# A change to a kernel

A Trainium2 kernel in raw Bass. Each change is traced through the code before it is run; then its result is given, and at the end why.

## The inputs

From the reference program:

~~~python
D_MODEL = 1024
BATCH = 1
SEQ = 512
DEPTH = 1
MEM_LEN = 256
HEAD_DIM = 64
CONV_CH = D_MODEL // 4
ATTN_HEADS = (3 * D_MODEL // 4) // HEAD_DIM
ATTN_WIDTH = ATTN_HEADS * HEAD_DIM
MIX_WIDTH = CONV_CH + ATTN_WIDTH
IN_WIDTH = 2 * CONV_CH + 3 * ATTN_WIDTH
CONV_KERNEL = 31
DILATED_BRANCHES = ((128, 1), (512, 4), (2048, 16))
ROPE_THETA = 10000.0
MEM_HEADS = 4
MEM_HEAD_DIM = D_MODEL // MEM_HEADS
N_GROUPS = 4
EXPERTS_PER_GROUP = 8
N_EXPERTS = N_GROUPS * EXPERTS_PER_GROUP
TOP_K = 2
EXPERT_FF = D_MODEL // 2
DISPATCH_BLOCK = 256
NORM_EPS = 1e-6
LN_EPS = 1e-5
N_HEADS_ATTN = 8
D_ATTN = N_HEADS_ATTN * HEAD_DIM
Q_BLOCK = 128
D_SSM = D_MODEL // 2
SSM_GROUP = 16
N_SSM_GROUPS = D_SSM // SSM_GROUP
SSM_STATE = 64
DT_MIN = 1e-3
DT_MAX = 1e-1
N_EXPERT_GROUPS = 4
N_EXPERTS_2 = N_EXPERT_GROUPS * EXPERTS_PER_GROUP
D_EXPERT = D_MODEL // 4
D_IN_PROJ = 3 * D_ATTN + N_HEADS_ATTN + D_SSM + 2 * D_MODEL
EPS = 1e-6
NEG_INF = -1e30
_drawn_inputs = setup_inputs
def setup_inputs(seed=0):
    out = dict(first_inputs(seed))
    for name, value in second_inputs(seed + 1).items():
        if name != "x":
            out[name + "_2"] = value
    return out
def setup_inputs(seed=0):
    import zlib
    import numpy as np
    out = dict(_drawn_inputs(seed))
    spreads = {}
    factors = {'xattn_norm_g': 4.065,
     'mem_norm_g': 3.891,
     'b_router': 5.224,
     'norm_mix_g_2': 3.472,
     'q_norm_g_2': 8.0,
     'k_norm_g_2': 6.496,
     'ssm_A_re_2': 64.0,
     'ssm_B_re_2': 3.155,
     'ssm_B_im_2': 3.254,
     'b_router_group_2': 28.421,
     'b_router_expert_2': 17.942,
     'b_group': 3.398,
     'norm_ffn_g_2': 5.241}
    for name, (base, spread) in spreads.items():
        noise = np.random.default_rng([zlib.crc32(name.encode()), seed]).standard_normal(out[name].shape)
        drawn = base * np.exp(spread * noise) if base else spread * noise
        out[name] = __import__('jax').numpy.asarray(drawn.astype(out[name].dtype))
    for name, factor in factors.items():
        out[name] = (out[name] * factor).astype(out[name].dtype)
    return out
~~~

## The kernel

This version passes the check below. Parts that the changes do not touch are left out, as marked.

~~~python
import math
from contextlib import ExitStack
import numpy as np
import concourse.bass as bass
from concourse import mybir
P = 128
F32 = mybir.dt.float32
I32 = mybir.dt.int32
ACT = mybir.ActivationFunctionType
ALU = mybir.AluOpType
AX = mybir.AxisListType.X
D = 1024
SEQ = 512
T = SEQ // P
KD = D // P
# ... lines 16 to 19 left out
HEADS = 12
AW = 768
IN1 = 2816
MEM_HEADS = 4
NE = 32
NG = 4
# ... lines 26 to 32 stand in the diff
SS = 16
NU = 4
CH = 128
RING = 4
EXPERT_RING = 6
WORK = 12288
# ... lines 39 to 45 left out
for _name, _w in [
    ("mix_g", KD), ("xattn_g", KD), ("mem_g", KD), ("moe_g", KD), ("conv_out_g", 2), ("attn_out_g", 6),
    ("dw_b", 2), ("dw_w", 2 * TAPS), ("mix2_g", KD), ("ffn2_g", KD), ("qn_g", 1), ("kn_g", 1),
# ... lines 49 to 67 left out
def shared_semaphores():
# ... lines 69 to 83 left out
    for family, tags in (("sum", (("g1", 24), ("m4", 12), ("r3", 8), ("q5", 8), ("r5", 8), ("u", 4), ("glu", 4),
# ... lines 85 to 87 left out
        for tag, n in tags:
            shared[f"{tag}_{family}"] = (f"dense_{family}", base)
            base += n
    for what, n in (("gexp", 1), ("gshift", 1), ("hmid", 16), ("logits", T), ("onehot", 1), ("ranks", 1), ("slots", 1),
                    ("table", 1), ("vexp", 1), ("vshift", 1), ("comb", 2 * T)):
        shared[f"{what}9"] = (f"{what}6", n)
    shared["wr9_in"] = ("wr6_in", 32)
    for j in range(4):
        shared[f"yg9_{j}"] = (f"yg6_{j}", 32)
    for slot in range(RING):
        shared[f"w_landed1_{slot}"] = (f"w_landed0_{slot}", 16 * 16 // RING)
# ... lines 99 to 104 stand in the diff
        def sb(name, shape, dt=F32):
# ... lines 106 to 111 stand in the diff
            return sems[name]
        def wait(eng, name, count):
            eng.wait_ge(S(name), SHARED.get(name, (name, 0))[1] + count)
        ps = es.enter_context(nc.psum_tensor("ps", [P, 8, 512], F32))
        ring = sb("ring", [P, EXPERT_RING, KD * 512])
        spare = ring[:, RING:EXPERT_RING, :].rearrange("p a n -> p (a n)")
        x = sb("x", [P, T, D])
        hT = sb("hT", [P, KD, SEQ])
        xn = sb("xn", [P, T, D])
        work = sb("work", [P, WORK])
        cols = sb("cols", [P, NCOL])
        rows = sb("rows", [P, NROW])
        ident = sb("ident", [P, P])
        junk = sb("junk", [P, D])
        junk2 = spare[:, 0:D]
# ... lines 127 to 147 left out
        def end_stage(name, eng):
            stage_n[name] += 1
            eng.drain().then_inc(S("stage_done"), 1)
            wait(eng, "stage_done", 4 * stage_n[name])
# ... lines 152 to 172 left out
        for nm, c0 in (("q", 0), ("k", 512), ("v", 1024)):
# ... lines 174 to 182 left out
        for i, (nm, w, c0, c1) in enumerate(chunks):
# ... lines 184 to 186 left out
        def weight(nm):
            _, _, slot, kt, w = place[nm]
            return ring[:, slot, 0:kt * w].rearrange("p (k n) -> p k n", k=kt)
        def arrived(pe, nm):
            part, j, slot, _, _ = place[nm]
            wait(pe, f"w_landed{int(part)}_{slot}", 16 * (j // RING + 1))
        def load_part(sp, part):
            for i, (nm, w, c0, c1) in enumerate(chunks):
                if (i >= n_first) != part:
                    continue
                _, j, slot, _, _ = place[nm]
                if j >= RING:
                    wait(sp, f"w_used{int(part)}", j - RING + 1)
                sp.dma_start(weight(nm), w[:, c0:c1].rearrange("(k p) n -> p k n", p=P)).then_inc(
# ... lines 201 to 203 left out
        def norm_act(tag, src, width, tiles, dst, gain, at=0, eps=EPS):
# ... lines 205 to 209 left out
        def transposed_act(tag, dst, gain, n=KD):
            for k in range(0, n, 2):
                wait(nc.scalar, tag + "_turned", k + 1)
                nc.scalar.activation(dst(k), ps[:, k, 0:dst(k).shape[-1]], ACT.Identity, scale=gain(k))
        def norm_dve(tag, src, width, tiles, mid, dst, gain, at=0, eps=EPS):
# ... lines 215 to 223 left out
        def transposed_dve(tag, dst, gain, n=KD):
            for k in range(1, n, 2):
                wait(nc.vector, tag + "_turned", k + 1)
                nc.vector.tensor_scalar(dst(k), ps[:, k, 0:dst(k).shape[-1]], gain(k), None, ALU.mult)
        def norm_pool(tag, tiles, at=0):
# ... lines 229 to 231 left out
        def norm_pe(tag, mid, tiles, n=KD):
            for k in range(n):
# ... lines 234 to 237 left out
                last.then_inc(S(tag + "_turned"), 1)
# ... lines 239 to 246 left out
        def residual_pe(tag, src, names, part):
            for n, nm in enumerate(names):
                arrived(nc.tensor, nm)
                for t in range(T):
                    last = accumulate(ps[:, n * T + t, :],
                                      [(src(k)[:, t * P:t * P + P], weight(nm)[:, k, :]) for k in range(KD)])
                    last.then_inc(S(tag + "_sum"), 1)
                wait(nc.tensor, tag + "_sum", T * (n + 1))
                nc.tensor.sem_inc(S(f"w_used{part}"), 1)
        def residual_dve(tag):
            for n in range(2):
                for t in range(T):
                    wait(nc.vector, tag + "_sum", n * T + t + 1)
# ... lines 260 to 274 left out
        posf, ang, turns = xn[:, 1, 0:SEQ], xn[:, 1, SEQ:D], xn[:, 2, 0:SEQ]
# ... lines 276 to 281 left out
            def L(i):
                link("dve", dve, i)
# ... lines 284 to 294 left out
        def stage1_pe(pe):
# ... lines 296 to 298 left out
            for g in range(16 + 2):
                if g < 16:
# ... lines 301 to 307 left out
                    wv = weight(f"in{f // 4}")
# ... lines 309 to 311 left out
                    if g in (3, 7, 11, 15):
                        wait(pe, "g1_sum", g + 1)
                        pe.sem_inc(S("w_used0"), 1)
                f = g - 2 - QK0
                if f >= 0:
                    wait(pe, "raw_ready", f + 1)
                    if f >= 2:
                        wait(pe, "swap_used", f - 1)
# ... lines 320 to 323 left out
            for c, w in ((4, 512), (5, 256)):
# ... lines 325 to 332 left out
                pe.sem_inc(S("w_used0"), 1)
            wait(pe, "conv_done", 2)
            wait(pe, "swap_used", 12)
# ... lines 336 to 339 left out
            last.then_inc(S("conv_turned"), 1)
            end_stage("pe", pe)
        def stage1_act(act):
# ... lines 343 to 346 left out
            wait(act, "angles", 1)
            nc.scalar.activation(sin_t, sin_t, ACT.Sin)
            nc.scalar.activation(cos_t, cos_t, ACT.Sin).then_inc(S("sines"), 1)
            for g in range(24):
# ... lines 351 to 356 left out
                elif g < 16:
                    f = g - 4
                    if f >= 2:
                        wait(act, "rot_c_ready", f - 1)
                        wait(act, "swapped", f - 1)
                    if g == 4:
                        wait(act, "g1_out", 4)
                    nc.scalar.copy(raw(f), ps[:, g % 6, :]).then_inc(S("raw_ready"), 1)
                    wait(act, "raw_ready", f + 1)
                    act.sem_inc(S("g1_out"), 1)
                else:
                    t, c = (g - 16) % T, (g - 16) // T
                    w = 512 if c == 0 else 256
                    nc.scalar.copy(v1[:, t, c * 512:c * 512 + w], ps[:, g % 6, 0:w]).then_inc(S("g1_out"), 1)
            wait(act, "conv_turned", 1)
            nc.scalar.copy(ctok[:, 0:2, :], ps[:, 6, :].rearrange("p (t n) -> p t n", t=2))
            nc.scalar.copy(ctok[:, 2:4, :], ps[:, 7, :].rearrange("p (t n) -> p t n", t=2)).then_inc(S("ctok_in"), 1)
# ... lines 374 to 378 left out
            def L(i):
                link("dve", dve, i)
# ... lines 381 to 421 left out
                dve.scalar_tensor_tensor(rot_c(f), raw(f), scale, cos_t, ALU.mult, ALU.mult).then_inc(S("rot_c_ready"), 1)
# ... lines 423 to 438 left out
            dve.tensor_scalar(st[:, 32:36], st[:, 24:28], 1.0 / CONV, LN_EPS, ALU.mult, ALU.add).then_inc(S("ln_var"), 1)
# ... lines 440 to 447 left out
            dve.tensor_scalar(st[:, 32:36], st[:, 24:28], 1.0 / CONV, EPS, ALU.mult, ALU.add).then_inc(S("ln_var"), 1)
# ... lines 449 to 454 left out
        def stage1_pool(pool):
            norm_pool("n1", T)
            end_stage("pool", pool)
            for f in range(12):
                wait(pool, "rot_c_ready", f + 1)
                wait(pool, "swap_used", f + 1)
                if f < 6:
                    for hh in range(2):
                        r = slice(64 * hh, 64 * hh + 64)
                        nc.gpsimd.tensor_tensor(q1[r, 2 * f + hh, :], big2[r, f % 2, 0:512], big2[r, f % 2, 512:1024],
                                                ALU.add).then_inc(S("rotated"), 1)
                else:
                    nc.gpsimd.tensor_tensor(k1[:, f - 6, :], rot_c(f), rot_s(f), ALU.add).then_inc(S("rotated"), 1)
                wait(pool, "rotated", ROT(f))
            for i in range(2):
                wait(pool, "ln_var", i + 1)
                nc.gpsimd.tensor_tensor(st[:, 36:40], st[:, 32:36], halves[:, 0:T], ALU.pow).then_inc(S("ln_rstd"), 1)
# ... lines 472 to 565 left out
        def mem_pe(pe):
            norm_pe("n4", lambda t: memn[:, t, :], MT)
            end_stage("pe", pe)
            for c in range(2):
# ... lines 570 to 576 left out
                pe.sem_inc(S("w_used0"), 1)
            for c in range(2):
# ... lines 579 to 586 left out
                pe.sem_inc(S("w_used0"), 1)
            end_stage("pe", pe)
        def mem_act(act):
            wait(act, "zeros", 1)
            act.dma_start(ymid.rearrange("(r p) n -> p r n", p=P),
                          zeros.unsqueeze(1).to_broadcast([P, NBLK * SLOT // P, D])).then_inc(S("ymid_zeroed"), 16)
# ... lines 593 to 595 left out
            for g in range(12):
                wait(act, "m4_sum", g + 1)
                if g < 8:
                    nc.scalar.copy(kx[:, g, :], ps[:, g, 0:MEM]).then_inc(S("m4_out"), 1)
                else:
                    c, t = (g - 8) // 2, g % 2
                    nc.scalar.copy(vx[:, t, c * 512:c * 512 + 512], ps[:, g - 8, :]).then_inc(S("m4_out"), 1)
# ... lines 603 to 616 left out
        def xattn_pe(pe):
            norm_pe("n5", xn_tile, T)
            end_stage("pe", pe)
            for c in range(2):
# ... lines 621 to 626 left out
                pe.sem_inc(S("w_used0"), 1)
# ... lines 628 to 654 left out
        def xattn_act(act):
# ... lines 656 to 661 left out
            for i in range(NX + 1):
# ... lines 663 to 668 left out
                if i >= 1 and i % T == 0:
                    h = i // T - 1
                    for e in range(2):
                        wait(act, "x5_pv", 2 * h + e + 1)
                        nc.scalar.copy(hT[:, 2 * h + e, :], ps[:, 4 + e, :]).then_inc(S("x5_out"), 1)
            end_stage("act", act)
            end_stage("act", act)
        def xattn_dve(dve):
# ... lines 677 to 679 left out
            for i in range(NX + 1):
                if i < NX:
                    wait(dve, "x5_scores", i + 1)
                    dve.tensor_reduce(rden[:, i:i + 1], ps[:, i % 2, 0:MEM], AX, ALU.max).then_inc(S("x5_rmax"), 1)
# ... lines 684 to 705 left out
        wr = A6.take(KD, NG + NE)
        E12 = A6.take(T, 2, NE)
        both = A6.take(T, NE)
        lg = A6.take(T, NG + NE)
        tmp_e = A6.take(T, NE)
        tmp_f = A6.take(T, NE)
        tg = A6.take(T, 8 * NG)
        cnt = A6.take(8, NE)
        Gb = A6.take(8, NTAB + 1)
        Bb = A6.take(8, NTAB)
        Ab = A6.take(8, SLOT)
        be_f = A6.take(NTAB, NE)
        dests = A6.take(8, 4)
# ... lines 719 to 727 stand in the diff
        hmid = nc.dram_tensor("hmid", [SEQ, D], F32).ap()
        ymid = nc.dram_tensor("ymid", [NBLK * SLOT, D], F32).ap()
        def moe_route_pe(pe, m):
            norm_pe(f"n{m}", xn_tile, T)
            end_stage("pe", pe)
            wait(pe, f"wr{m}_in", 32)
            for t in range(T):
                last = accumulate(ps[:, t, 0:NG + NE], [(hT[:, k, t * P:t * P + P], wr[:, k, :]) for k in range(KD)])
                last.then_inc(S(f"logits{m}"), 1)
            wait(pe, f"onehot{m}", 1)
            for t in range(T):
                last = accumulate(ps[:, 4, t * NE:t * NE + NE],
                                  [(ones[:, :], both[:, u, :]) for u in range(t)] + [(tri[:, :], both[:, t, :])])
            accumulate(ps[:, 5, 0:NE], [(ones[:, :], both[:, u, :]) for u in range(T)]).then_inc(S(f"ranks{m}"), 1)
            wait(pe, f"slots{m}", 1)
            accumulate(ps[0:SLOT, 6, 0:NTAB], [(Ab[:, c, :], Bb[:, c, :]) for c in range(8)]).then_inc(S(f"table{m}"), 1)
            end_stage("pe", pe)
        def moe_route_act(act, m, gain):
            norm_act(f"n{m}", x_tile, D, T, hT_tile, gains(gain))
            wait(act, f"n{m}_xn", T)
            act.dma_start(hmid.rearrange("(t p) n -> p t n", p=P), xn[:, :, :]).then_inc(S(f"hmid{m}"), 16)
# ... lines 749 to 753 left out
            wait(act, f"hmid{m}", 16)
            end_stage("act", act)
        def moe_route_dve(dve, m, gain, bias):
            def L(i):
                link("dve", dve, i)
# ... lines 759 to 791 left out
            dve.sem_inc(S(f"vshift{m}"), 1)
# ... lines 793 to 815 left out
            L(dve.tensor_tensor(Gb[:, :, :], dests[:, :, 0:1].to_broadcast(sh(NTAB + 1)),
                                row("iota_blk").unsqueeze(1).to_broadcast(sh(NTAB + 1)), ALU.is_ge))
            L(dve.tensor_tensor(Bb[:, :, :], Gb[:, :, 0:NTAB], Gb[:, :, 1:NTAB + 1], ALU.subtract))
            L(dve.tensor_reduce(dests[:, :, 1:2], Gb[:, :, 1:NTAB + 1], AX, ALU.add))
            L(dve.scalar_tensor_tensor(dests[:, :, 2], dests[:, :, 1], -float(SLOT), dests[:, :, 0], ALU.mult, ALU.add))
            L(dve.tensor_tensor(Ab[:, :, :], dests[:, :, 2:3].to_broadcast(sh(SLOT)),
                                row("iota_slot").unsqueeze(1).to_broadcast(sh(SLOT)), ALU.is_equal))
# ... lines 823 to 826 left out
            bshape = [1, NTAB, NE]
            L(dve.tensor_scalar(Gb[0:1, 0, 0:NTAB], row("iota_blk")[0:1, 0:NTAB], 1.0 / SLOT, None, ALU.mult))
            L(dve.tensor_tensor(be_f[0:1, :, :], Gb[0:1, 0, 0:NTAB].unsqueeze(2).to_broadcast(bshape),
                                cnt[0:1, 2, :].unsqueeze(1).to_broadcast(bshape), ALU.is_ge))
            L(dve.tensor_reduce(Gb[0:1, 1, 0:NTAB].unsqueeze(2), be_f[0:1, :, :], AX, ALU.add))
# ... lines 832 to 837 stand in the diff
        def moe_route_pool(pool, m, wg, wre):
            pool.dma_start(wr[:, :, 0:NG], wg.rearrange("(k p) n -> p k n", p=P)).then_inc(S(f"wr{m}_in"), 16)
            pool.dma_start(wr[:, :, NG:NG + NE], wre.rearrange("(k p) n -> p k n", p=P)).then_inc(S(f"wr{m}_in"), 16)
# ... lines 841 to 922 stand in the diff
                                  ).then_inc(S(f"xT{m}_ready"), 1)
# ... lines 924 to 986 stand in the diff
                if j >= 4:
                    wait(pool, f"comb{m}", j - 3)
                pool.indirect_dma_start(out=yg(j), out_offset=None, in_=ymid,
                                        in_offset=bass.IndirectOffsetOnAxis(ap=dest_i[:, j:j + 1], axis=0)
                                        ).then_inc(S(f"yg{m}_{j % 4}"), 16)
            end_stage("pool", pool)
        def combine_dve(dve, m):
            for j in range(8):
                t = j // 2
                wait(dve, f"yg{m}_{j % 4}", 16 * (j // 4 + 1))
# ... lines 997 to 1027 left out
        def final_act(act):
            wait(act, "yfree", 1)
            act.dma_start(final_g, a["final_norm_g"].unsqueeze(0).to_broadcast([P, D])).then_inc(S("fg_in"), 16)
# ... lines 1031 to 1037 left out
        def final_dve(dve):
            dve.sem_inc(S("yfree"), 1)
            wait(dve, "nf_sumsq", T)
            dve.tensor_scalar(st[:, 8:12], st[:, 0:4], 1.0 / D, EPS, ALU.mult, ALU.add).then_inc(S("nf_var"), 1)
# ... lines 1042 to 1054 left out
        def s5_prep_pe(pe):
# ... lines 1056 to 1060 left out
            pe.sem_inc(S("w_used1"), 1)
            wait(pe, "wf_in", 16)
            accumulate(ps[0:H2, 4, :], [(wfv[:, k, :], hT[:, k, :]) for k in range(KD)]).then_inc(S("f_sum"), 1)
# ... lines 1064 to 1079 left out
        def s5_prep_dve(dve):
            def L(i):
                link("dve", dve, i)
# ... lines 1083 to 1086 left out
            dve.sem_inc(S("sp_ra"), 1)
            L(dve.tensor_tensor(sc[:, 2, :], ai, sc[:, 0, :], ALU.mult))
            sin_cos_dve(dve, sc[:, 2, :], sc[:, 4, :], sc[:, 5, :], sc[:, 6, :], True)
            dve.sem_inc(S("sp_ang"), 1)
# ... lines 1091 to 1096 left out
            turn = wk_(4096, SS, CH)
# ... lines 1098 to 1108 left out
            dve.sem_inc(S("sp_tab"), 1)
# ... lines 1110 to 1141 left out
        def s5_pe(pe):
            for q in range(NU):
                wait(pe, "s5_padded", q + 1)
# ... lines 1145 to 1151 left out
                wait(pe, "s5_mats", q + 1)
                for j in range(4):
                    n = 4 * q + j
                    if n >= 2:
                        wait(pe, "s5_in_read", n - 1)
# ... lines 1157 to 1159 left out
                    last.then_inc(S("s5_in"), 1)
# ... lines 1161 to 1167 left out
        def s5_act(act):
            for q in range(NU):
# ... lines 1170 to 1177 left out
                for c in range(2):
                    for j in range(4):
                        for h in range(2):
                            g = 2 * j + h
                            nc.scalar.activation(BP[:, 4 * c + j, g * 16:g * 16 + 16],
                                                 Bbar[:, c, (4 * q + j) * 16:(4 * q + j) * 16 + 16], ACT.Identity,
                                                 scale=col("half", h)).then_inc(S("s5_pad_steps"), 1)
                            nc.scalar.activation(CP[:, 4 * c + j, h * 64:h * 64 + 64], Cn[:, c, :], ACT.Identity,
                                                 scale=col("group_of", g)).then_inc(S("s5_pad_steps"), 1)
                wait(act, "s5_pad_steps", 32 * (q + 1))
                act.sem_inc(S("s5_padded"), 1)
# ... lines 1189 to 1191 left out
                for h in range(2):
                    nc.scalar.copy(BT[:, 4 * h:4 * h + 4, :], ps[:, h, :].rearrange("p (a b) -> p a b", a=4)).then_inc(
                        S("s5_mat_steps"), 1)
                    nc.scalar.copy(CT[:, 4 * h:4 * h + 4, :], ps[:, 2 + h, :].rearrange("p (a b) -> p a b", a=4)
                                   ).then_inc(S("s5_mat_steps"), 1)
                wait(act, "s5_mat_steps", 4 * (q + 1))
                act.sem_inc(S("s5_mats"), 1)
            end_stage("act", act)
        def s5_dve(dve):
            def L(i):
                link("dve", dve, i)
            v4 = lambda v: v.rearrange("p (c t) -> p c t", t=CH)
            k = 0
            for q in range(NU):
                if q:
                    wait(dve, "s5_y", q)
                for j in range(4):
# ... lines 1209 to 1212 left out
                    wait(dve, "s5_in", s + 1)
                    if k >= 2:
                        wait(dve, "s5_added", 2 * (k - 1))
                    pb = prod[k % 2]
                    for o, (l, r) in enumerate(((re, C), (im, Sn), (im, C), (re, Sn))):
                        ins = dve.tensor_tensor(v4(pb[o]), l, r, ALU.mult).then_inc(S("s5_prod"), 1)
                    wait(dve, "s5_prod", 4 * (k + 1))
                    dve.sem_inc(S("s5_in_read"), 1)
                    k += 1
                wait(dve, "s5_added", 2 * k)
# ... lines 1223 to 1241 left out
                for j in range(4):
# ... lines 1243 to 1245 left out
                    wait(dve, "s5_added", 2 * (k - 1))
# ... lines 1247 to 1249 left out
                        dve.tensor_tensor(v4(pb[o]), l, r, ALU.mult).then_inc(S("s5_prod"), 1)
# ... lines 1251 to 1294 left out
            def L(i):
                link("dve", dve, i)
# ... lines 1297 to 1319 left out
        def fox_in_pe(pe):
            for c, nm in enumerate(("q", "k", "v")):
# ... lines 1322 to 1329 left out
                pe.sem_inc(S("w_used1"), 1)
# ... lines 1331 to 1337 left out
        def fox_in_act(act):
# ... lines 1339 to 1343 left out
            for g in range(12):
                wait(act, "fox_sum", g + 1)
                if g < 8:
# ... lines 1347 to 1350 left out
                    nc.scalar.copy(qk[:, g, :], ps[:, g, :]).then_inc(S("fox_out"), 1)
                else:
                    nc.scalar.copy(v2[:, g - 8, :], ps[:, g - 8, :]).then_inc(S("fox_out"), 1)
# ... lines 1354 to 1363 left out
        def fox_place(eng, i):
            for h in range(2):
                r = slice(64 * h, 64 * h + 64)
                dst = q2[r, 2 * i + h, :] if i < 4 else k2[r, i - 4, :]
# ... lines 1368 to 1374 left out
            def L(i):
                link("dve", dve, i)
# ... lines 1377 to 1413 left out
        def fox_pe(pe):
            wait(pe, "causal_in", 16)
            for i in range(N2 + 2):
                if i < N2:
# ... lines 1418 to 1423 left out
                    nc.tensor.matmul(ps[:, i % 2, n - P:n], ident[:, :], causal, start=False, stop=True).then_inc(
# ... lines 1425 to 1497 left out
        def mix2_pe(pe):
            for f in range(KD):
                c, i = f // 4, f % 4
                for b, (nm, src, kt) in enumerate((("ga", hT, KD), ("gs", hT, KD), ("pa", oT, 4), ("ps", ysT, 4))):
# ... lines 1502 to 1508 left out
                    accumulate(ps[:, 4 * (f % 2) + b, :], [(weight(f"{nm}{c}")[:, k, i * P:i * P + P], src[:, k, :])
                                                           for k in range(kt)]).then_inc(S("mx_sum"), 1)
                if i == 3:
                    wait(pe, "mx_sum", 4 * (f + 1))
                    pe.sem_inc(S("w_used1"), 4)
# ... lines 1514 to 1548 left out
        def _(sp):
            sp.dma_start(x[:, :, :], a["x"][0].rearrange("(t p) n -> p t n", p=P)).then_inc(S("x_in"), 16)
            for dst, src in ((cols[:, :], a["cols"]), (rows[:, :], a["rows"].to_broadcast([P, NROW])),
                             (ident[:, :], a["ident"]), (mask1[:, :], a["mask1"]),
                             (tri[:, :], a["tri"]), (tokid[:, :], a["tokid"]),
                             (posi[:, :], a["positions"].unsqueeze(0).to_broadcast([P, SEQ]))):
                sp.dma_start(dst, src).then_inc(S("par_in"), 16)
            wait(sp, "stage_done", 4)
# ... lines 1557 to 1567 stand in the diff
        @block.tensor
        def _(pe):
            wait(pe, "par_in", 16 * 7)
            stage1_pe(pe)
            attn1_pe(pe)
            mem_pe(pe)
            mix_pe(pe)
            residual_pe("r3", lambda k: hT[:, k, :], ["w_out0", "w_out1"], 0)
# ... lines 1576 to 1582 stand in the diff
            end_stage("pe", pe)
            s5_prep_pe(pe)
            s5_pe(pe)
            glu_pe(pe)
            fox_in_pe(pe)
# ... lines 1588 to 1594 stand in the diff
            stage1_act(act)
            act.dma_start(memx, a["mem"][0].rearrange("(t p) n -> p t n", p=P)).then_inc(S("mem_in"), 16)
            attn1_act(act)
            mem_act(act)
            norm_act("nm", o1, AW, T, lambda k: hT[:, k, :], mix_gain)
            end_stage("act", act)
# ... lines 1601 to 1607 stand in the diff
            s5_act(act)
            glu_act(act)
            fox_in_act(act)
# ... lines 1611 to 1617 stand in the diff
            stage1_dve(dve)
            attn1_dve(dve)
            mem_dve(dve)
            norm_dve("nm", o1, AW, T, o1, lambda k: hT[:, k, :], mix_gain)
            end_stage("dve", dve)
            residual_dve("r3")
# ... lines 1624 to 1630 stand in the diff
            s5_dve(dve)
            glu_dve(dve)
            fox_in_dve(dve)
# ... lines 1634 to 1640 stand in the diff
        def _(pool):
            nc.gpsimd.memset(ones[:, :], 1.0)
            stage1_pool(pool)
            end_stage("pool", pool)
            mem_pool(pool)
            norm_pool("nm", T)
# ... lines 1647 to 1740 left out
~~~

## The check

Each version is built for the chip and then run in the instruction-level simulator with its race detector on. The run must end, and the outputs must be finite and agree with the reference within bounds. A version can fail by a data race, a semaphore race, a deadlock, NaN or inf, wrong values, a read of memory that it has not written, or a refusal by the build. The simulator fills memory that was never written with NaN and refuses most reads of bytes that still belong to an earlier tile.

## Change 1, to the kernel above

~~~diff
--- before.py
+++ after.py
@@ -26,7 +26,7 @@
 EG = NE // NG
 SLOT = 64
 NBLK = 48
-NTAB = NBLK + 2
+NTAB = NBLK + 4
 FF1 = 512
 FF2 = 256
 H2 = 8
@@ -99,6 +99,21 @@
     shared["w_used1"] = ("w_used0", 16)
     return shared
 SHARED = shared_semaphores()
+def recycled_semaphores():
+    names = [f"{a}6{b}" for a in ("h", "xT", "hT", "silu", "tokcol", "y", "up", "down")
+             for b in {"h": ("_sum", "_ready", "_turned"), "xT": ("_turned", "_ready"), "hT": ("_ready",),
+                       "silu": ("",), "tokcol": ("",), "up": ("_0", "_1"),
+                       "down": ("_0", "_1"),
+                       "y": ("_ready", "_sum0", "_sum1", "_store0", "_store1", "_store2", "_store3")}[a]]
+    taken = {name.replace("6", "9"): name for name in names}
+    later = ("up9_2", "up9_3", "down9_2", "down9_3", "y9_sum2", "y9_sum3", "s5_added", "s5_in", "s5_in_read",
+             "s5_mat_steps", "s5_mats", "s5_pad_steps", "s5_padded", "s5_prod")
+    earlier = ("raw_ready", "rot_c_ready", "swapped", "swap_used", "rotated", "conv_tap", "conv_turned", "conv_done",
+               "ln_var", "ln_rstd", "ln_sig", "ln_done", "angles", "sines")
+    assert len(later) == len(earlier)
+    taken.update(zip(later, earlier))
+    return taken
+RECYCLED = recycled_semaphores()
 def build(nc, a, out):
     es = ExitStack()
     with es:
@@ -106,6 +121,7 @@
             return es.enter_context(nc.sbuf_tensor(name, shape, dt))
         sems = {}
         def S(name):
+            name = RECYCLED.get(name, name)
             name = SHARED.get(name, (name, 0))[0]
             if name not in sems:
                 sems[name] = es.enter_context(nc.semaphore(name))
@@ -719,9 +735,9 @@
         gates = sb("gates", [P, 8])
         dest_i = sb("dest_i", [P, 8], I32)
         rowtok = sb("rowtok", [SLOT, NTAB], I32)
-        tokcol = sb("tokcol", [SLOT, 2], I32)
+        tokcol = sb("tokcol", [SLOT, 4], I32)
         blk_e = sb("blk_e", [1, NTAB + 2], I32)
-        n_blk = sb("n_blk", [1, 2], I32)
+        n_blk = sb("n_blk", [1, 4], I32)
         tri = sb("tri", [P, P])
         ones = sb("ones", [P, P])
         tokid = sb("tokid", [P, T])
@@ -832,6 +848,11 @@
             L(dve.tensor_scalar(Gb[0:1, 1, 0:NTAB], Gb[0:1, 1, 0:NTAB], float(NE - 1), None, ALU.min))
             L(dve.tensor_copy(blk_e[0:1, 0:NTAB], Gb[0:1, 1, 0:NTAB]))
             L(dve.tensor_copy(n_blk[0:1, 0:1], cnt[0:1, 2, NE - 1:NE]))
+            for c in range(2):
+                turn = Gb[0:1, 3 + c, 0:NBLK // 4]
+                L(dve.tensor_scalar(turn, Gb[0:1, 0, 2 * c:NBLK:4], cnt[0:1, 2, NE - 1:NE], None, ALU.is_lt))
+                L(dve.tensor_reduce(Gb[0:1, 2, c:c + 1], turn, AX, ALU.add))
+            L(dve.tensor_copy(n_blk[0:1, 1:3], Gb[0:1, 2, 0:2]))
             wait(dve, f"table{m}", 1)
             L(dve.tensor_copy(rowtok[:, :], ps[0:SLOT, 6, 0:NTAB]))
             end_stage("dve", dve)
@@ -841,82 +862,103 @@
             norm_pool(f"n{m}", T)
             end_stage("pool", pool)
             end_stage("pool", pool)
-        xg = work[:, 2 * D:4 * D].rearrange("p (a n) -> p a n", a=2)
-        yb = work[:, 4 * D:6 * D].rearrange("p (a n) -> p a n", a=2)
+        xg = work[:, 0:4 * D].rearrange("p (a n) -> p a n", a=4)
+        yb = work[:, 4 * D:6 * D].rearrange("p (a n) -> p a n", a=4)
         xTb = work[:, 6 * D:7 * D].rearrange("p (a k s) -> p a k s", a=2, k=KD)
         hb = work[:, 7 * D:8 * D].rearrange("p (a n) -> p a n", a=2)
         gb = work[:, 8 * D:9 * D].rearrange("p (a n) -> p a n", a=2)
         hTb = work[:, 9 * D:10 * D].rearrange("p (a k s) -> p a k s", a=2, k=8)
         def step(eng):
             eng.sem_inc(S("steps"), 1)
-        def moe_pe(pe, m, ff):
+        def expert_views(ff, places, g):
+            size = EXPERT_RING * KD * 512 // places
+            wv = ring[:, :, :].rearrange("p a n -> p (a n)")[:, g * size:(g + 1) * size]
+            return (wv[:, 0:KD * ff].rearrange("p (k n) -> p k n", k=KD),
+                    wv[:, KD * ff:2 * KD * ff].rearrange("p (k n) -> p k n", k=KD),
+                    wv[:, 2 * KD * ff:2 * KD * ff + ff // P * D].rearrange("p (k n) -> p k n", n=D))
+        def moe_pe(pe, m, ff, places):
             hw = ff // 2
             nch = hw // P
             nb = pe.value_load(n_blk[0:1, 0:1], min_val=0, max_val=NBLK)
-            def turn_x(b, p):
-                wait(pe, f"xg{m}_{p}", b)
+            def turn_x(landed, q):
+                pe.wait_ge(S(f"xg{m}_{q}"), landed)
                 step(pe)
                 for k in range(KD):
-                    last = nc.tensor.transpose(ps[:, 4, k * SLOT:k * SLOT + SLOT], xg[0:SLOT, p, k * P:k * P + P],
+                    last = nc.tensor.transpose(ps[:, 4, k * SLOT:k * SLOT + SLOT], xg[0:SLOT, q, k * P:k * P + P],
                                                ident[0:SLOT, 0:SLOT])
                 last.then_inc(S(f"xT{m}_turned"), 1)
-            for p in range(2):
-                pe.sem_inc(S(f"y{m}_sum{p}"), 1)
+            for g in range(places):
+                pe.sem_inc(S(f"y{m}_sum{g}"), 1)
+            pe.sem_inc(S(f"h{m}_sum"), 2 * places)
             turn_x(16, 0)
-            with pe.Fori(0, NBLK // 2) as i:
-                with pe.If(i * 2 < nb):
-                    for p in range(2):
-                        b = i * 2 + p
-                        wv = ring[:, 3 * p:3 * p + 3, :].rearrange("p a n -> p (a n)")
-                        w1 = wv[:, 0:KD * ff].rearrange("p (k n) -> p k n", k=KD)
-                        w3 = wv[:, KD * ff:2 * KD * ff].rearrange("p (k n) -> p k n", k=KD)
-                        w2 = wv[:, 2 * KD * ff:2 * KD * ff + ff // P * D].rearrange("p (k n) -> p k n", n=D)
-                        wait(pe, f"we{m}_{p}", i * 48 + 48)
-                        wait(pe, f"xT{m}_ready", b + 1)
-                        wait(pe, f"h{m}_ready", b + 1)
-                        for w, bank in ((w1, 0), (w3, 1)):
-                            for k in range(KD):
-                                for hf in range(2):
-                                    last = nc.tensor.matmul(ps[64 * hf:64 * hf + 64, bank, 0:hw], xTb[:, p, k, :],
-                                                            w[:, k, hf * hw:hf * hw + hw],
-                                                            start=k == 0, stop=k == KD - 1)
-                            last.then_inc(S(f"h{m}_sum"), 1)
-                        turn_x(i * 16 + 16 * (p + 1) , 1 - p)
-                        wait(pe, f"h{m}_ready", b + 2)
-                        wait(pe, f"hT{m}_ready", b + 1)
-                        for c in range(nch):
-                            last = nc.tensor.transpose(ps[:, 5, c * P:c * P + P], hb[:, p, c * P:c * P + P], ident[:, :])
-                        last.then_inc(S(f"h{m}_turned"), 1)
-                        wait(pe, f"hT{m}_ready", b + 2)
-                        wait(pe, f"y{m}_ready", b + 1)
-                        for c in range(2 * nch):
+            with pe.Fori(0, NBLK // 4) as i:
+                for q in range(4):
+                    b, p, g = i * 4 + q, q % 2, q % places
+                    use = i * (4 // places) + q // places
+                    if p == 0:
+                        pair = pe.If(b < nb)
+                        pair.__enter__()
+                    w1, w3, w2 = expert_views(ff, places, g)
+                    pe.wait_ge(S(f"up{m}_{g}"), use * 32 + 32)
+                    pe.wait_ge(S(f"xT{m}_ready"), b + 1)
+                    pe.wait_ge(S(f"h{m}_ready"), b + 1)
+                    for w, bank in ((w1, 0), (w3, 1)):
+                        for k in range(KD):
                             for hf in range(2):
-                                last = nc.tensor.matmul(ps[64 * hf:64 * hf + 64, 6, :],
-                                                        hTb[:, p, (c % nch) * 2 + c // nch, :],
-                                                        w2[:, c, hf * 512:hf * 512 + 512],
-                                                        start=c == 0, stop=c == 2 * nch - 1)
-                        last.then_inc(S(f"y{m}_sum{p}"), 1)
-            end_stage("pe", pe)
-        def moe_act(act, m, ff):
+                                last = nc.tensor.matmul(ps[64 * hf:64 * hf + 64, bank, 0:hw], xTb[:, p, k, :],
+                                                        w[:, k, hf * hw:hf * hw + hw],
+                                                        start=k == 0, stop=k == KD - 1)
+                        last.then_inc(S(f"h{m}_sum"), 1)
+                    turn_x(i * 16 + (16 if q < 3 else 32), (q + 1) % 4)
+                    pe.wait_ge(S(f"h{m}_ready"), b + 2)
+                    pe.wait_ge(S(f"hT{m}_ready"), b + 1)
+                    for c in range(nch):
+                        last = nc.tensor.transpose(ps[:, 5, c * P:c * P + P], hb[:, p, c * P:c * P + P], ident[:, :])
+                    last.then_inc(S(f"h{m}_turned"), 1)
+                    pe.wait_ge(S(f"down{m}_{g}"), use * 16 + 16)
+                    pe.wait_ge(S(f"hT{m}_ready"), b + 2)
+                    pe.wait_ge(S(f"y{m}_ready"), b + 1)
+                    for c in range(2 * nch):
+                        for hf in range(2):
+                            last = nc.tensor.matmul(ps[64 * hf:64 * hf + 64, 6, :],
+                                                    hTb[:, p, (c % nch) * 2 + c // nch, :],
+                                                    w2[:, c, hf * 512:hf * 512 + 512],
+                                                    start=c == 0, stop=c == 2 * nch - 1)
+                    last.then_inc(S(f"y{m}_sum{g}"), 1)
+                    if p == 1:
+                        pair.__exit__(None, None, None)
+            end_stage("pe", pe)
+        def moe_act(act, m, ff, places):
             hw = ff // 2
             nb = act.value_load(n_blk[0:1, 0:1], min_val=0, max_val=NBLK)
             act.sem_inc(S(f"y{m}_ready"), 1)
-            with act.Fori(0, NBLK // 2) as i:
-                with act.If(i * 2 < nb):
-                    for p in range(2):
-                        b = i * 2 + p
-                        wait(act, f"h{m}_sum", b * 2 + 1)
-                        nc.scalar.activation(gb[:, p, 0:hw], ps[:, 0, 0:hw], ACT.Silu).then_inc(S(f"silu{m}"), 1)
-                        wait(act, f"y{m}_sum{p}", i + 2)
-                        wait(act, f"y{m}_stored", i * 16 + 16)
-                        nc.scalar.copy(yb[:, p, 0:512], ps[:, 6, :]).then_inc(S(f"y{m}_ready"), 1)
-            end_stage("act", act)
-        def moe_dve(dve, m, ff, gain):
+            for q in range(4):
+                act.sem_inc(S(f"y{m}_store{q}"), 32)
+            with act.Fori(0, NBLK // 4) as i:
+                for q in range(4):
+                    b, p, g = i * 4 + q, q % 2, q % places
+                    use = i * (4 // places) + q // places
+                    if p == 0:
+                        pair = act.If(b < nb)
+                        pair.__enter__()
+                    act.wait_ge(S(f"h{m}_sum"), b * 2 + 2 * places + 1)
+                    nc.scalar.activation(gb[:, p, 0:hw], ps[:, 0, 0:hw], ACT.Silu).then_inc(S(f"silu{m}"), 1)
+                    act.wait_ge(S(f"y{m}_sum{g}"), use + 2)
+                    act.wait_ge(S(f"y{m}_store{q}"), i * 32 + 32)
+                    nc.scalar.copy(yb[:, q, :], ps[:, 6, :]).then_inc(S(f"y{m}_ready"), 1)
+                    act.wait_ge(S(f"y{m}_ready"), b + 2)
+                    for hf in range(2):
+                        act.dma_start(ymid[bass.ds(b * SLOT, SLOT), hf * 512:hf * 512 + 512],
+                                      yb[64 * hf:64 * hf + 64, q, :]).then_inc(S(f"y{m}_store{q}"), 16)
+                    if p == 1:
+                        pair.__exit__(None, None, None)
+            end_stage("act", act)
+        def moe_dve(dve, m, ff, gain, places):
             hw = ff // 2
             nch = hw // P
             nb = dve.value_load(n_blk[0:1, 0:1], min_val=0, max_val=NBLK)
             def take_x(n, p):
-                wait(dve, f"xT{m}_turned", n + 1)
+                dve.wait_ge(S(f"xT{m}_turned"), n + 1)
                 g0 = COLS[gain][0]
                 dve.tensor_tensor(xTb[:, p, :, :], ps[:, 4, :].rearrange("p (k s) -> p k s", k=KD),
                                   cols[:, g0:g0 + KD].unsqueeze(2).to_broadcast([P, KD, SLOT]), ALU.mult
@@ -924,63 +966,73 @@
             dve.sem_inc(S(f"h{m}_ready"), 1)
             dve.sem_inc(S(f"hT{m}_ready"), 1)
             take_x(0, 0)
-            with dve.Fori(0, NBLK // 2) as i:
-                with dve.If(i * 2 < nb):
-                    for p in range(2):
-                        b = i * 2 + p
-                        wait(dve, f"silu{m}", b + 1)
-                        wait(dve, f"h{m}_sum", b * 2 + 2)
-                        dve.tensor_tensor(hb[:, p, 0:hw], gb[:, p, 0:hw], ps[:, 1, 0:hw], ALU.mult).then_inc(
-                            S(f"h{m}_ready"), 1)
-                        take_x(b + 1, 1 - p)
-                        wait(dve, f"h{m}_turned", b + 1)
-                        dve.tensor_copy(hTb[:, p, 0:2 * nch, :],
-                                        ps[:, 5, 0:nch * P].rearrange("p (c s) -> p c s", s=SLOT)).then_inc(
-                            S(f"hT{m}_ready"), 1)
+            with dve.Fori(0, NBLK // 4) as i:
+                for q in range(4):
+                    b, p = i * 4 + q, q % 2
+                    if p == 0:
+                        pair = dve.If(b < nb)
+                        pair.__enter__()
+                    dve.wait_ge(S(f"silu{m}"), b + 1)
+                    dve.wait_ge(S(f"h{m}_sum"), b * 2 + 2 * places + 2)
+                    dve.tensor_tensor(hb[:, p, 0:hw], gb[:, p, 0:hw], ps[:, 1, 0:hw], ALU.mult).then_inc(
+                        S(f"h{m}_ready"), 1)
+                    take_x(b + 1, 1 - p)
+                    dve.wait_ge(S(f"h{m}_turned"), b + 1)
+                    dve.tensor_copy(hTb[:, p, 0:2 * nch, :],
+                                    ps[:, 5, 0:nch * P].rearrange("p (c s) -> p c s", s=SLOT)).then_inc(
+                        S(f"hT{m}_ready"), 1)
+                    if p == 1:
+                        pair.__exit__(None, None, None)
             end_stage("dve", dve)
         def moe_pool(pool, m):
-            wait(pool, "ymid_zeroed", 16)
+            pool.wait_ge(S("ymid_zeroed"), 16)
             nb = pool.value_load(n_blk[0:1, 0:1], min_val=0, max_val=NBLK)
-            def gather(b, p, n):
-                nc.gpsimd.tensor_copy(tokcol[:, p:p + 1], rowtok[:, bass.ds(b, 1)]).then_inc(S(f"tokcol{m}"), 1)
-                wait(pool, f"tokcol{m}", n + 1)
+            turns = [pool.value_load(n_blk[0:1, 1 + c:2 + c], min_val=4, max_val=NBLK // 4) for c in range(2)]
+            def gather(b, q, n):
+                nc.gpsimd.tensor_copy(tokcol[:, q:q + 1], rowtok[:, bass.ds(b, 1)]).then_inc(S(f"tokcol{m}"), 1)
+                pool.wait_ge(S(f"tokcol{m}"), n + 1)
                 step(pool)
-                pool.indirect_dma_start(out=xg[0:SLOT, p, :], out_offset=None, in_=hmid,
-                                        in_offset=bass.IndirectOffsetOnAxis(ap=tokcol[:, p:p + 1], axis=0)
-                                        ).then_inc(S(f"xg{m}_{p}"), 16)
-            pool.sem_inc(S(f"y{m}_stored"), 16)
-            gather(0, 0, 0)
-            gather(1, 1, 1)
-            with pool.Fori(0, NBLK // 2) as i:
-                with pool.If(i * 2 < nb):
-                    for p in range(2):
-                        b = i * 2 + p
-                        wait(pool, f"xg{m}_{p}", i * 16 + 16)
-                        wait(pool, f"xT{m}_turned", b + 1)
-                        gather(b + 2, p, b + 2)
-                        wait(pool, f"y{m}_ready", b + 2)
-                        for hf in range(2):
-                            pool.dma_start(ymid[bass.ds(b * SLOT, SLOT), hf * 512:hf * 512 + 512],
-                                           yb[64 * hf:64 * hf + 64, p, 0:512]).then_inc(S(f"y{m}_store{p}"), 16)
-                        wait(pool, f"y{m}_store{p}", i * 32 + 32)
-                        if p == 1:
-                            pool.sem_inc(S(f"y{m}_stored"), 16)
-                            wait(pool, f"xg{m}_0", i * 16 + 32)
-                            wait(pool, f"xg{m}_1", i * 16 + 32)
-            end_stage("pool", pool)
-        def moe_sp(sp, m, wa, wb, wc, ff):
+                pool.indirect_dma_start(out=xg[0:SLOT, q, :], out_offset=None, in_=hmid,
+                                        in_offset=bass.IndirectOffsetOnAxis(ap=tokcol[:, q:q + 1], axis=0)
+                                        ).then_inc(S(f"xg{m}_{q}"), 16)
+            for q in range(4):
+                gather(q, q, q)
+            with pool.Fori(0, NBLK // 4) as i:
+                for q in range(4):
+                    b, p = i * 4 + q, q % 2
+                    if p == 0:
+                        pair = pool.If(b < nb)
+                        pair.__enter__()
+                    pool.wait_ge(S(f"xg{m}_{q}"), i * 16 + 16)
+                    pool.wait_ge(S(f"xT{m}_turned"), b + 1)
+                    gather(b + 4, q, b + 4)
+                    if p == 1:
+                        pair.__exit__(None, None, None)
+            for q in range(4):
+                pool.wait_ge(S(f"y{m}_store{q}"), turns[q // 2] * 32 + 32)
+                pool.wait_ge(S(f"xg{m}_{q}"), turns[q // 2] * 16 + 16)
+            step(pool)
+            end_stage("pool", pool)
+        def moe_sp(sp, m, wa, wb, wc, ff, places):
             nb = sp.value_load(n_blk[0:1, 0:1], min_val=0, max_val=NBLK)
-            with sp.Fori(0, NBLK // 2) as i:
-                with sp.If(i * 2 < nb):
-                    for p in range(2):
-                        b = i * 2 + p
-                        e = sp.value_load(blk_e[0:1, bass.ds(b, 1)], min_val=0, max_val=NE - 1)
-                        wv = ring[:, 3 * p:3 * p + 3, :].rearrange("p a n -> p (a n)")
-                        wait(sp, f"y{m}_sum{p}", i + 1)
-                        for w, c0, kt, n in ((wa, 0, KD, ff), (wb, KD * ff, KD, ff), (wc, 2 * KD * ff, ff // P, D)):
-                            sp.dma_start(wv[:, c0:c0 + kt * n].rearrange("p (k n) -> p k n", k=kt),
-                                         w[0, bass.ds(e, 1)].rearrange("o (k p) n -> p (o k) n", p=P)
-                                         ).then_inc(S(f"we{m}_{p}"), 16)
+            with sp.Fori(0, NBLK // 4) as i:
+                for q in range(4):
+                    b, p, g = i * 4 + q, q % 2, q % places
+                    use = i * (4 // places) + q // places
+                    if p == 0:
+                        pair = sp.If(b < nb)
+                        pair.__enter__()
+                    e = sp.value_load(blk_e[0:1, bass.ds(b, 1)], min_val=0, max_val=NE - 1)
+                    views = expert_views(ff, places, g)
+                    sp.wait_ge(S(f"h{m}_sum"), b * 2 + 2)
+                    for w, dst in ((wa, views[0]), (wb, views[1])):
+                        sp.dma_start(dst, w[0, bass.ds(e, 1)].rearrange("o (k p) n -> p (o k) n", p=P)
+                                     ).then_inc(S(f"up{m}_{g}"), 16)
+                    sp.wait_ge(S(f"y{m}_sum{g}"), use + 1)
+                    sp.dma_start(views[2], wc[0, bass.ds(e, 1)].rearrange("o (k p) n -> p (o k) n", p=P)
+                                 ).then_inc(S(f"down{m}_{g}"), 16)
+                    if p == 1:
+                        pair.__exit__(None, None, None)
         yg = lambda j: work[:, (j % 4) * D:(j % 4) * D + D]
         def combine_pool(pool, m):
             for j in range(8):
@@ -1557,11 +1609,11 @@
             sp.dma_start(perm, a["perm"]).then_inc(S("perm_in"), 16)
             load_part(sp, False)
             wait(sp, "stage_done", 4 * STAGES_TO_MOE1)
-            moe_sp(sp, 6, a["w1"], a["w3"], a["w2"], FF1)
+            moe_sp(sp, 6, a["w1"], a["w3"], a["w2"], FF1, 2)
             wait(sp, "stage_done", 4 * STAGES_TO_PART2)
             load_part(sp, True)
             wait(sp, "stage_done", 4 * STAGES_TO_MOE2)
-            moe_sp(sp, 9, a["w_expert_gate_2"], a["w_expert_up_2"], a["w_expert_down_2"], FF2)
+            moe_sp(sp, 9, a["w_expert_gate_2"], a["w_expert_up_2"], a["w_expert_down_2"], FF2, 4)
             wait(sp, "final", 1)
             sp.dma_start(out[0].rearrange("(t p) n -> p t n", p=P), x[:, :, :]).then_inc(S("out_stored"), 16)
             wait(sp, "out_stored", 16)
@@ -1576,7 +1628,9 @@
             end_stage("pe", pe)
             xattn_pe(pe)
             moe_route_pe(pe, 6)
-            moe_pe(pe, 6, FF1)
+            moe_pe(pe, 6, FF1, 2)
+            for name in sorted(RECYCLED.values()):
+                pe.sem_clear(S(name))
             end_stage("pe", pe)
             end_stage("pe", pe)
             norm_pe("n7", xn_tile, T)
@@ -1588,7 +1642,7 @@
             fox_pe(pe)
             mix2_pe(pe)
             moe_route_pe(pe, 9)
-            moe_pe(pe, 9, FF2)
+            moe_pe(pe, 9, FF2, 4)
             end_stage("pe", pe)
         @block.scalar
         def _(act):
@@ -1601,7 +1655,7 @@
             end_stage("act", act)
             xattn_act(act)
             moe_route_act(act, 6, "moe_g")
-            moe_act(act, 6, FF1)
+            moe_act(act, 6, FF1, 2)
             end_stage("act", act)
             final_act(act)
             s5_prep_act(act)
@@ -1611,7 +1665,7 @@
             fox_act(act)
             mix2_act(act)
             moe_route_act(act, 9, "ffn2_g")
-            moe_act(act, 9, FF2)
+            moe_act(act, 9, FF2, 4)
             end_stage("act", act)
         @block.vector
         def _(dve):
@@ -1624,7 +1678,7 @@
             end_stage("dve", dve)
             xattn_dve(dve)
             moe_route_dve(dve, 6, "moe_g", "route_b1")
-            moe_dve(dve, 6, FF1, "moe_g")
+            moe_dve(dve, 6, FF1, "moe_g", 2)
             combine_dve(dve, 6)
             final_dve(dve)
             s5_prep_dve(dve)
@@ -1634,7 +1688,7 @@
             fox_dve(dve)
             mix2_dve(dve)
             moe_route_dve(dve, 9, "ffn2_g", "route_b2")
-            moe_dve(dve, 9, FF2, "ffn2_g")
+            moe_dve(dve, 9, FF2, "ffn2_g", 4)
             combine_dve(dve, 9)
             dve.sem_inc(S("final"), 1)
         @block.gpsimd
~~~

### Trace

1. Hunks in order.
- NTAB goes from 50 to 52.
- RECYCLED is added, and `S` maps names through it.
- tokcol is widened to 4 columns and n_blk to 4.
- DVE counts the turns of each pair into n_blk[1:3].
- xg becomes work 0:4D in four slots. yb becomes four slots of 512. expert_views is new.
- moe_pe, moe_act, moe_dve, moe_pool and moe_sp now loop 12 times over four blocks. Weight loads split into up and down, and the ymid stores move to act.
- The callers pass places 2 and 4. PE clears the recycled semaphores after MoE 6.

2. Space and views. With places=2 a place has 6·4096/2 = 12288 elements, and the views need 4096+4096+4·1024 = 12288. With places=4 it has 6144, and they need 2048+2048+2·1024 = 6144. Both fit exactly. yb is 2048/4 = 512 wide and ends at 6D, where xTb begins. Growth in Gb, Bb and be_f is small.

3. Turn counts. Gb[0,0] holds the block numbers. The slices 0:48:4 and 2:48:4 have 12 elements each, as does `turn`. Row 1 is finished, and rows 2 to 4 of Gb have no later reader, because PE's table uses Ab and Bb. Is min_val=4 safe? 512 tokens times two choices is 1024 rows, so at least 16 blocks: 4i<16 gives 4 and 4i+2<16 gives 4. The upper end is below 48 blocks, giving at most 12. The scalar is fp32 [1,1] on the same partition, which is legal, and each step is inside `L`.

4. Gathers. The initial four set xg_q to 16 and tokcol to 4. At i=0, q=0 pool waits xg_0≥16 and xT_turned≥1, then gathers block 4 with n=4 and waits tokcol≥5. At i=11, q=3 it reads rowtok column 51, the last of 52, which the `rowtok[:, :]` copy writes. Is tokcol[:, q] overwritten under a running DMA? The wait xg_q≥16i+16 covers the previous full count, so no.

5. PE's turns. Block 4i+q+1 for q<3 is in slot q+1 and needs 16i+16. For q=3 it is slot 0 at 16i+32, which pool gathered in iteration i at q=0. When only the first pair of a turn runs, its q=1 turns slot 2 at 16i+16, gathered by the previous turn. A slot is gathered again only after its xT_turned, so no later increment can stand in for the one awaited.

6. h_sum starts at 2·places. For block b, SP needs w1 and w3 of block b−places consumed: 2·places + 2(b−places) + 2 = 2b+2, the value waited. For places=2, b=5 that is 12, met by block 3's second group. act waits 2b+2·places+1 and DVE +2, which match the first and second group of block b.

7. down and y_sum. y_sum_g starts at 1. For places=2 the uses are 2i,2i,2i+1,2i+1; for places=4 they are i. SP waits use+1, so the previous use is finished. PE waits up≥32·use+32 and down≥16·use+16, the full counts. Can SP and PE block each other? SP's down for b waits on y of b−places, whose weights were issued earlier, and the next up waits only on older groups. No cycle.

8. PSUM and double buffers. Banks 0 and 1 are refilled after h_ready≥b+1, meaning DVE finished block b−1, itself behind silu. Bank 4 waits xT_ready≥b+1, bank 5 hT_ready≥b+1, bank 6 y_ready≥b+1. hb, gb, xTb and hTb alternate by p. Their writers wait on h_sum of block b, which follows PE's reads of b−2 (of b−1 for xTb) and, through h_ready, DVE's read of gb for b−2.

9. Stores. y_store_q starts at 32, then takes two increments of 16 per turn. At i=3 act waits 128 = 32+3·32, the full total. act waits y_ready≥b+2 after its own copy before starting the DMA. Does a store race with the zeroing of ymid, which act never waits for? pool waits `ymid_zeroed` before any gather, and each store follows a gather through PE's y_sum. Closed.

10. The Trainium skill's DMA page says a DMA semaphore should be dedicated and 0 at first DMA use. y_store receives 32 from `act.sem_inc` first. The increment is on the issuing engine ahead of the DMAs, it is a multiple of 16, and every wait is for a full total. The printed code shows no check that rejects it. A risk stays open.

11. End of MoE. pool waits y_store ≥ 32·turns+32 and xg ≥ 16·turns+16 for each q, the final totals. Its end_stage therefore covers act's stores, which act's own drain would not. combine_pool then reads ymid and overwrites work 0:4D safely.

12. New xg bytes in work 0:2D. Routing views may lie there (A6's start is left out), but every engine's route ends in end_stage before the first gather.

13. The clear. PE clears after the end_stage inside moe_pe, so act, dve and pool are past their waits. SP takes no part in that stage. Can SP still be waiting on h6_sum or y6_sum? Its last waits precede its last up and down DMAs, and PE waited for those. All up, down and y_store increments have landed by steps 7 and 11. Before PE's next end_stage, act goes straight to its own end_stage, and dve and pool use comb and yg names, which are not recycled. SP uses recycled names only after STAGES_TO_MOE2.

14. Bases. The MoE loops use `wait_ge(S(...))` without a SHARED base. The 9-names map to cleared 6-names, so base 0 is right. xg9 is not recycled, and its final count depends on data, so a fixed base for it is implausible. Parts of SHARED are left out, so whether an earlier name such as conv_turned sits in a family cannot be read. The s5 waits take base 0 unless listed there.

15. Manual `pair.__enter__` and `__exit__` enclose q=0,1 and q=2,3 in order, so the blocks nest properly inside Fori. All engines use the same b<nb.

16. Weighing. The counts agree at first, middle and last trips for both places values. The riskiest new access is the clearing of semaphores with SP outside the stage; PE's waits on up and down close it for SP, and pool's y_store wait closes it for the stores. What remains is the preset DMA semaphore and the unseen SHARED lines. A pass is forecast.

Verdict before the run: it passes the check (chance of passing: 77 in 100).

### Result

The version passed the check.

## Why change 1 passed

A near version failed with a semaphore race:

~~~text
SemaphoreRace: Pool (I-8646) drains, which waits for semaphore $153 xg6_2 to reach 288, the software DGE's count for the DMAs it queued on it, but the semaphore is at 144 after being decremented or cleared without a dma_reset: on hardware Pool is still waiting (dma_reset the semaphore before clearing it).
~~~

From that version to this one:

~~~diff
--- before.py
+++ after.py
@@ -101,7 +101,7 @@
 SHARED = shared_semaphores()
 def recycled_semaphores():
-    names = [f"{a}6{b}" for a in ("h", "xT", "hT", "silu", "tokcol", "y", "xg", "up", "down")
+    names = [f"{a}6{b}" for a in ("h", "xT", "hT", "silu", "tokcol", "y", "up", "down")
              for b in {"h": ("_sum", "_ready", "_turned"), "xT": ("_turned", "_ready"), "hT": ("_ready",),
-                       "silu": ("",), "tokcol": ("",), "xg": ("_0", "_1", "_2", "_3"), "up": ("_0", "_1"),
+                       "silu": ("",), "tokcol": ("",), "up": ("_0", "_1"),
                        "down": ("_0", "_1"),
                        "y": ("_ready", "_sum0", "_sum1", "_store0", "_store1", "_store2", "_store3")}[a]]
~~~

The delicate part is the recycling. After the first MoE, PE runs `pe.sem_clear(S(name))` over `RECYCLED.values()`, and the second MoE counts again from zero. A semaphore that Pool's indirect DMAs increment must stay out of that list, unless it gets a dma_reset before the clear.

The near version listed `"xg": ("_0", "_1", "_2", "_3")`. Its message gives the rule: the software DGE keeps its own count of what it queued, and a clear without a dma_reset does not lower that count. The numbers fit two MoE passes. `xg6_2` stood at 144 after the clear, which is 16 from the prologue gather plus 16·8 for eight turns. Pool's drain expected 288 = 144 + 144. The drain is likely the one in an `end_stage` of the second MoE.

Here `names` has no `xg`, so `xg9_q` is its own semaphore, never cleared, and the semaphore and DGE counts agree. The DMA semaphores that are still cleared, `up6_*`, `down6_*` and `y6_store*`, are incremented by `sp.dma_start` and `act.dma_start`, which the Trainium skill's DMA page calls HWDGE. The clear is also ordered: PE has waited for every up and down load, and pool for `turns[q // 2] * 32 + 32`, before the stage ends.

The trace in hindsight. The forecast was right. Step 13 decided it, with steps 7 and 11: they close the ordering of the clear. The Pool DGE count that broke the near version was never asked about. Step 14 notes only "xg9 is not recycled" and uses it for bases.

Step 14 is false in "The 9-names map to cleared 6-names": six map elsewhere, `up9_2`, `up9_3`, `down9_2`, `down9_3`, `y9_sum2` and `y9_sum3`, to `raw_ready` through `conv_tap`. Those are cleared too.

Step 10's doubt about the preset `y_store` is settled for the checker only; the chip was not run. Steps 12 and 14 rested on left-out lines, and the pass shows no fault there under the checker.

To carry over. When semaphores are cleared for reuse, find which engine's DMAs increment each one: by the message, a semaphore used by Pool's software DGE needs a dma_reset before the clear, however well the clear is ordered with the waits.
